# A change to a kernel

A Trainium2 kernel in Tile for eight cores. Each change is traced through the code before it is run; then its result is given, and at the end why.

## The inputs

From the reference program:

~~~python
D_MODEL = 1024
BATCH = 1
SEQ = 256
DEPTH = 2
CHUNK = 64
MEM_LEN = 256
D_MIX = D_MODEL
D_POOL = D_MIX // 4
D_SCONV = (D_MIX - D_POOL) // 2
D_CONF = D_MIX - D_POOL - D_SCONV
POOL_WINDOWS = (2, 4, 8, 16)
N_POOL_GROUPS = len(POOL_WINDOWS)
POOL_GROUP = D_POOL // N_POOL_GROUPS
SCONV_WIDTH = 3
CONF_WIDTH = 31
SPLITS = (D_POOL, D_POOL + D_SCONV, D_POOL + 2 * D_SCONV, D_POOL + 3 * D_SCONV,
          D_POOL + 3 * D_SCONV + D_CONF)
D_IN = D_POOL + 3 * D_SCONV + 2 * D_CONF
N_MEM_HEADS = 4
MEM_HEAD_DIM = D_MODEL // N_MEM_HEADS
D_FF = 2816
N_EXPERTS = 8
TOP_K = 2
D_FF_EXPERT = 3584
N_DENSE = (DEPTH + 1) // 2
N_MOE = DEPTH // 2
EPS = 1e-6
kernel_name = "hybrid_pool_sconv_conformer_moe_trunk"
_drawn_inputs = setup_float32
def setup_float32(seed: int = 0) -> dict:
    key = jax.random.key(0)
    ks = jax.random.split(key, 32)
    def nrm(k, shape, scale):
        return jax.random.normal(k, shape, dtype=jnp.float32) * scale
    def gain(k, shape):
        return 1.0 + 0.1 * jax.random.normal(k, shape, dtype=jnp.float32)
    L = DEPTH
    return {
        'x': nrm(ks[0], (BATCH, SEQ, D_MODEL), 1.0),
        'mem': nrm(ks[1], (BATCH, MEM_LEN, D_MODEL), 1.0),
        'mix_norm_g': gain(ks[2], (L, D_MODEL)),
        'w_in': nrm(ks[3], (L, D_MODEL, D_IN), D_MODEL ** -0.5),
        'pool_w': nrm(ks[4], (L, N_POOL_GROUPS, POOL_GROUP, POOL_GROUP), POOL_GROUP ** -0.5),
        'pool_scale': gain(ks[5], (L, D_POOL)),
        'sconv_w': nrm(ks[6], (L, SCONV_WIDTH, D_SCONV), SCONV_WIDTH ** -0.5),
        'conf_w': nrm(ks[7], (L, CONF_WIDTH, D_CONF), CONF_WIDTH ** -0.5),
        'conf_b': nrm(ks[8], (L, D_CONF), 0.02),
        'conf_ln_g': gain(ks[9], (L, D_CONF)),
        'conf_ln_b': nrm(ks[10], (L, D_CONF), 0.02),
        'group_norm_g': gain(ks[11], (L, D_MIX)),
        'w_out': nrm(ks[12], (L, D_MIX, D_MODEL), D_MIX ** -0.5),
        'mem_norm_g': gain(ks[13], (D_MODEL,)),
        'w_mem_kv': nrm(ks[14], (D_MODEL, 2 * D_MODEL), D_MODEL ** -0.5),
        'xattn_norm_g': gain(ks[15], (L, D_MODEL)),
        'w_q': nrm(ks[16], (L, D_MODEL, D_MODEL), D_MODEL ** -0.5),
        'w_o': nrm(ks[17], (L, D_MODEL, D_MODEL), D_MODEL ** -0.5),
        'ffn_norm_g': gain(ks[18], (L, D_MODEL)),
        'w_gu_dense': nrm(ks[19], (N_DENSE, D_MODEL, 2 * D_FF), D_MODEL ** -0.5),
        'w_down_dense': nrm(ks[20], (N_DENSE, D_FF, D_MODEL), D_FF ** -0.5),
        'w_router': nrm(ks[21], (N_MOE, D_MODEL, N_EXPERTS), D_MODEL ** -0.5),
        'w_gu_moe': nrm(ks[22], (N_MOE, N_EXPERTS, D_MODEL, 2 * D_FF_EXPERT), D_MODEL ** -0.5),
        'w_down_moe': nrm(ks[23], (N_MOE, N_EXPERTS, D_FF_EXPERT, D_MODEL), D_FF_EXPERT ** -0.5),
        'final_norm_g': gain(ks[24], (D_MODEL,)),
    }
def setup_float32(seed=0):
    import zlib
    import numpy as np
    out = dict(_drawn_inputs(seed))
    spreads = {}
    factors = {'xattn_norm_g': 2.779}
    for name, (base, spread) in spreads.items():
        noise = np.random.default_rng([zlib.crc32(name.encode()), seed]).standard_normal(out[name].shape)
        drawn = base * np.exp(spread * noise) if base else spread * noise
        out[name] = __import__('jax').numpy.asarray(drawn.astype(out[name].dtype))
    for name, factor in factors.items():
        out[name] = (out[name] * factor).astype(out[name].dtype)
    return out
def setup_inputs():
    return {k: jnp.asarray(v).astype(jnp.bfloat16) for k, v in setup_float32(0).items()}
~~~

## The kernel

This version passes the check below. Parts that the changes do not touch are left out, as marked.

~~~python
import contextlib
import numpy as np
import concourse.bass as bass
import concourse.tile as tile
from concourse import mybir
BF = mybir.dt.bfloat16
F32 = mybir.dt.float32
ACT = mybir.ActivationFunctionType
ALU = mybir.AluOpType
AX = mybir.AxisListType
G8 = [list(range(8))]
M8 = ("core_a", "core_b", "hbm")
EPS = 1e-6
D, T = 1024, 256
FF = 2816
FE = 3584
KB = 1024
WINDOW = 6
S_FEW, S_MANY = 88, 112
S_MORE = ((112, 128), (240, 16))
def input_shard_spec():
    return {
# ... lines 23 to 35 left out
NJ = 416
NCB = NJ + 128 + 128 + 256 + 2
def _consts_bf():
    ident = np.zeros((128, NJ), np.float32)
    ident[:, 160:288] = np.eye(128)
    tri = np.triu(np.ones((128, 128), np.float32), 1)
    ones = np.ones((128, 128), np.float32)
    iota = np.tile(np.arange(256, dtype=np.float32)[None, :], (128, 1))
    ind1 = np.zeros((128, 2), np.float32)
    ind1[64:96, 0] = 1.0
    ind1[0:48, 1] = 1.0
    return np.concatenate([ident, tri, ones, iota, ind1], axis=1)
def _pool_mats():
    m = np.zeros((4, 128, 2, 256), np.float32)
    for g, w in enumerate((2, 4, 8, 16)):
        a = np.zeros((256, 256), np.float32)
        for t in range(256):
            lo = max(0, t - w + 1)
            a[lo:t + 1, t] = 1.0 / min(t + 1, w)
            a[t, t] -= 1.0
        m[g] = a.reshape(2, 128, 256).transpose(1, 0, 2)
    return m
def kernel(tc, ins, outs):
# ... lines 59 to 63 left out
    ET = mybir.EngineType
    with tc.sbuf_pool(name="pp", bufs=1) as pp, tc.sbuf_pool(name="big", bufs=1) as big, \
            tc.psum_pool(name="ps", bufs=5) as psp, \
            tc.manual_schedule(engines={ET.PE, ET.Activation, ET.DVE}), contextlib.ExitStack() as stack:
        V, A, PE, P_ = nc.vector, nc.scalar, nc.tensor, nc.gpsimd
        tt, stt, ts = V.tensor_tensor, V.scalar_tensor_tensor, V.tensor_scalar
        act, mm = A.activation, PE.matmul
        def ps(shape, dt=F32, name="ps"):
            return psp.tile(shape, dt, name=name, tag="ps", bufs=5)
        def pl_(shape, dt=F32, name="pl"):
            return psp.tile(shape, dt, name=name, tag="lg", bufs=2)
        class Region:
            def __init__(self, base, size):
                self.base, self.size, self.cur = base, size, 0
            def reset(self, cur=0):
                self.cur = cur
            def __call__(self, shape, dt, name):
                n = int(np.prod(shape[1:])) * (4 if dt == F32 else 2)
                n = (n + 31) // 32 * 32
                assert self.cur + n <= self.size, (name, self.cur, n, self.size)
                t = big.tile(shape, dt, name=name, offset=self.base + self.cur)
                self.cur += n
                return t
        RA = Region(0, 80 * KB)
        RD = Region(112 * KB, 40 * KB)
        W = Region(152 * KB, 16 * KB)
        A.preload_act_table_set("natural_log_exp_and_others")
        CB = pp.tile([128, NCB - NJ], BF, name="CB")
        IDT = pp.tile([128, NJ], BF, name="IDT")
        CF = pp.tile([128, 2], F32, name="CF")
        V.memset(CF[:, 0:1], EPS)
        V.memset(CF[:, 1:2], -float(np.log(16.0)))
        ident, tri, ones = IDT[:, 160:288], CB[:, 0:128], CB[:, 128:256]
        iota, ind1 = CB[:, 256:512], CB[0:96, 512:514]
# ... lines 98 to 100 left out
        wmp = psp.tile([128, 512], F32, name="wmp", tag="wm", bufs=1)
        def warm(n, w=None):
            w = CB[:, 0:512] if w is None else w
            for _ in range(n):
                mm(wmp[:], w[:, 0:128], w, start=True, stop=True)
        bulk = []
        win = [WINDOW]
        def wrow(dst, src):
            i = nc.sync.dma_start(dst, src)
            if len(bulk) >= WINDOW + 8:
                tc.add_manual_dep(i.ins, bulk[-win[0]].ins.name,
                                  mybir.DependencyInfo(mybir.DependencyClass.Sync, mybir.DependencyReason.DATA),
                                  reason="bounds the bytes queued ahead of an exchange")
            bulk.append(i)
# ... lines 115 to 118 left out
        VR = RA([64, 128], BF, "VR")
        VA = RA([8, 128], BF, "VA")
        CW = RA([62, 384], BF, "CW")
        CFB = [R([1, 384], BF, f"CFB{l}") for l, R in ((0, RA), (1, RD))]
# ... lines 123 to 127 left out
        xalls = [pp.tile([128, 8, 288], BF, name=f"xall{i}") for i in range(2)]
        for t in xalls:
            V.memset(t[:, :, 0:32], 0.0)
        rx0 = pp.tile([128, 8, 256], BF, name="rx0")
        rx1 = pp.tile([128, 8, 256], BF, name="rx1")
        S8s = [pp.tile([128, 8, 2], F32, name=f"S8{i}") for i in range(2)]
        S16 = pp.tile([128, 8, 4], F32, name="S16")
        yc_all = pp.tile([128, 8, 96], BF, name="yc_all")
# ... lines 136 to 143 left out
        def vrow(key, ap, n, c0=0, w=128, eng=None, at=None):
            r = nrow[0] if at is None else at
            (eng or P_).dma_start(VR[r:r + n, c0:c0 + w], ap)
            if at is None:
                rows[key] = r
                nrow[0] += n
# ... lines 150 to 163 left out
        def load_wc(l, R):
            w = ins["w_in"][l, :, :].rearrange("(k p) c -> p k c", p=128)
            Wc[l] = []
            for k2 in range(4):
                t = R([128, 2, 768], BF, f"wc{l}{k2}")
                if l == 0:
                    wrow(t[:], w[:, 2 * k2:2 * k2 + 2, 1408:2176])
                else:
                    for i in range(2):
                        wrow(t[:, i, :], w[:, 2 * k2 + i, 1408:2176])
                Wc[l].append(t)
        def load_wab(l, R):
            w = ins["w_in"][l, :, :].rearrange("(k p) c -> p k c", p=128)
            Wab[l] = R([128, 8, 144], BF, f"wab{l}")
            for i, base in enumerate((256, 640, 1024)):
                wrow(Wab[l][:, :, 48 * i:48 * i + 48], w[:, :, bass.ds(sp_pid * 48 + base, 48)])
            Wp[l] = R([128, 8, 64], BF, f"wp{l}")
            wrow(Wp[l][:], w[:, :, bass.ds((sp_pid // 2) * 64, 64)])
            PW[l] = R([64, 32], BF, f"pw{l}")
            wrow(PW[l][:], ins["pool_w"][l, 0, :, :])
        def load_out(l, R):
            wo = ins["w_out"][l, :, :]
            Woc[l] = R([128, 3, 128], BF, f"woc{l}")
            wrow(Woc[l][:], wo[640:1024, :].rearrange("(k p) c -> p k c", p=128))
            Woab[l] = R([96, 8, 128], BF, f"woab{l}")
            wrow(Woab[l][0:48, :, :], wo[256:640, :].rearrange("(r p) c -> p r c", p=48))
            wrow(Woab[l][64:96, :, :], wo[0:256, :].rearrange("(r p) c -> p r c", p=32))
        def load_attn(l, R):
            Wq[l] = R([128, 8, 256], BF, f"wq{l}")
            for k in range(0, 8, 2):
                wrow(Wq[l][:, k:k + 2, :], ins["w_q"][l, k * 128:(k + 2) * 128, :].rearrange("(k p) c -> p k c", p=128))
            Wo[l] = R([128, 8, 128], BF, f"wo{l}")
            for k in range(0, 8, 4):
                wrow(Wo[l][:, k:k + 4, :], ins["w_o"][l, k * 128:(k + 4) * 128, :].rearrange("(k p) c -> p k c", p=128))
# ... lines 198 to 200 left out
        dv_half = V.snap(dv_pid % 2)
# ... lines 202 to 211 left out
        PM = RD([128, 2, 256], BF, "PM")
# ... lines 213 to 239 left out
        wrt = pp.tile([128, 8, 9], BF, name="wrt")
# ... lines 241 to 245 left out
        GW, DW = {}, {}
        SLOT = {0: 5, 1: 6, 2: 0, 3: 1, 4: 2, 5: 3, 6: 4}
        def load_gu(j):
            t = big.tile([128, 2, 8, 512], BF, name=f"gw{j}", offset=SLOT[j] * 16 * KB)
            for b in range(2):
                for k in range(8):
                    wrow(t[:, b, k, :], wgu[:, k, b * FE + j * 512:b * FE + (j + 1) * 512])
            GW[j] = t
        def load_dn(j):
            t = big.tile([128, 4, D], BF, name=f"dw{j}", offset=(112 + 8 * j) * KB)
            for i in range(4):
                for h in range(2):
                    wrow(t[:, i, h * 512:(h + 1) * 512], wdn[:, 4 * j + i, h * 512:(h + 1) * 512])
            DW[j] = t
        win[0] = WINDOW
        load_gu(0)
        load_gu(1)
        def rsqrt(dst, src, n):
            act(dst, src, ACT.Ln, bias=epsc[0:src.shape[0], :], scale=1.0 / n)
            act(dst, dst, ACT.Exp, scale=-0.5)
        def sigmoid_of(dst, src):
            act(dst, src, ACT.Exp, scale=-1.0)
            act(dst, dst, ACT.Ln, bias=1.0)
            act(dst, dst, ACT.Exp, scale=-1.0)
        def send(dst, src, pat, a2a=False):
            sem = sems.pop(0)
            inc = cc.remote_dma_broadcast_einops(dst, src, remote_sem=sem, **{"rearrange" if a2a else "repeat": pat})
            return sem, inc, dst
        def recv(*tokens):
            for sem, inc, dst in tokens:
                cc.wait_inc(sem, inc, acquire=[dst])
        def rms_stats(src, o):
            ss = pp.tile([128, 2], F32, name="ss", bufs=2)
            act(o[:, 0, :], src[:, 0, :], ACT.Square, accum_out=ss[:, 0:1])
            stt(o[:, 1, :], src[:, 1, :], 1.0, src[:, 1, :], ALU.mult, ALU.mult, accum_out=ss[:, 1:2])
            rr = pp.tile([128, 2], F32, name="rr", bufs=2)
            rsqrt(rr[:], ss[:], D)
            return rr
        def transpose_gain(src, dst_fn, gfn, k2, both=True):
            p = ps([128, 2, 256], BF)
            for kk in range(2):
                for n in range(2):
                    k = 2 * k2 + kk
                    PE.transpose(p[:, kk, n * 128:(n + 1) * 128], src[:, n, k * 128:(k + 1) * 128], ident)
            ts(dst_fn(2 * k2), p[:, 0, :], gfn(2 * k2), None, ALU.mult)
            if both:
                act(dst_fn(2 * k2 + 1), p[:, 1, :], ACT.Copy, scale=gfn(2 * k2 + 1))
            else:
                ts(dst_fn(2 * k2 + 1), p[:, 1, :], gfn(2 * k2 + 1), None, ALU.mult)
        VT = pp.tile([128, 64], F32, name="VT")
        def vec(key, i=0, n=1):
            return VT[:, rows[key] + i:rows[key] + i + n]
        warm(6, wz[:])
        rr0 = rms_stats(xt, xn)
        g0 = pp.tile([128, 8], F32, name="g0")
# ... lines 301 to 316 left out
        xres = pp.tile([128, T], F32, name="xres")
        xgp = pp.tile([128, T], F32, name="xgp")
        def late_small():
            p = ps([128, 64], BF)
            PE.transpose(p[:], VR[:], IDT[0:64, 160:224])
            V.tensor_copy(VT[:], p[:])
            p = ps([128, 256], BF)
            for n in range(2):
                PE.transpose(p[:, n * 128:(n + 1) * 128], xres0[:, n, :], ident)
            A.copy(xres[:], p[:])
        KT = RD([128, 2, 256], BF, "KT")
        Vm = RD([128, 2, 256], BF, "Vm")
        def mem_pieces():
            mn = big.tile([128, D], BF, name="mn", offset=0)
            mT = big.tile([128, 8, 256], BF, name="mT", offset=4 * KB)
            ms = pp.tile([128, 2], F32, name="ms")
            rm = pp.tile([128, 2], F32, name="rm")
            kp, vp = [None], [None]
            def stats(n):
                act(mn[:], memt[:, n, :], ACT.Square, accum_out=ms[:, n:n + 1])
            def tr(k2):
                transpose_gain(memt, lambda k: mT[:, k, :], lambda k: vec("memg", k), k2, False)
            def k_mm(j):
                if j == 0:
                    kp[0] = ps([128, 2, 256])
                for k in range(8):
                    mm(kp[0][:, j, :], wkv[:, k, j * 128:(j + 1) * 128], mT[:, k, :], start=(k == 0), stop=(k == 7))
            def k_out():
                rsqrt(rm[:], ms[:], D)
                p = ps([128, 256])
                row_of(p, hilo(rm[:], 2), 128)
                r = pp.tile([128, 256], F32, name="rmr", tag="me")
                A.copy(r[:], p[:])
                for j in range(2):
                    tt(KT[:, j, :], kp[0][:, j, :], r[:], ALU.mult)
            def v_mm(j):
                p = ps([128, 256])
                for k in range(8):
                    mm(p[:], mT[:, k, j * 128:(j + 1) * 128], wkv[:, k, 256:512], start=(k == 0), stop=(k == 7))
                act(Vm[:, j, :], p[:], ACT.Copy, scale=rm[:, j:j + 1])
            return stats, tr, k_mm, k_out, v_mm
        nx = [0]
        def prep_x(gv):
            ts(xgp[:], xres[:], gv, None, ALU.mult)
        def send_x(dp, gv, wn=7):
            xall, S8 = xalls[nx[0] % 2], S8s[nx[0] % 2]
            nx[0] += 1
            xg = pp.tile([128, T], BF, name="xg", tag="xg")
# ... lines 365 to 367 left out
            sq = pp.tile([128, 2, 256], BF, name="sq", tag="dgs")[:, 0, :]
# ... lines 369 to 373 left out
            s1 = pp.tile([128, 2], F32, name="s1")
# ... lines 375 to 378 left out
        def s_sum(S8):
            ss = pp.tile([128, 2], F32, name="ssum2", bufs=2)
            V.tensor_reduce(ss[:], S8[:].rearrange("p r n -> p n r"), AX.X, ALU.add)
            return ss
        def hilo(c, n):
            h = pp.tile([128, 2, 4], BF, name="hl", bufs=2)
            V.tensor_copy(h[:, 0, 0:n], c)
            tt(h[:, 1, 0:n], c, h[:, 0, 0:n], ALU.subtract)
            return h[:, :, 0:n]
        def row_of(p, h, M):
            n = h.shape[2]
            for v in range(2):
                for i in range(n):
                    mm(p[:, i * 128:(i + 1) * 128], h[:, v, i:i + 1].broadcast_to([128, M]), ident,
                       start=(v == 0 and i == 0), stop=(v == 1), skip_group_check=True)
        def r_tok(S8):
            rt = pp.tile([128, 2], F32, name="rt", bufs=2)
            rsqrt(rt[:], s_sum(S8)[:], D)
            return rt
        def mixer(l, h, S8, gnext, mem=None):
# ... lines 399 to 402 left out
            def zmm(z, base, k, ct, **kw):
                mm(z[:, ct, 0:62], wc[k // 2][:, k % 2, base + ct * 128:base + (ct + 1) * 128], h[:, k, bass.ds(pe_win, 62)], **kw)
# ... lines 405 to 415 left out
            def zsm(i, k0=0, k1=8):
                if k0 == 0:
                    zs[i] = ps([48, 256], name=f"zs{i}")
                for k in range(k0, k1):
                    mm(zs[i][:], wab[:, k, 48 * i:48 * i + 48], h[:, k, 32:288], start=(k == 0), stop=(k == 7))
# ... lines 421 to 424 left out
            gm = pp.tile([48, 2, 256], F32, name="gm", tag="me")
# ... lines 426 to 468 left out
            def taps(k0, k1):
                win = bass.AP(tensor=hc[:].tensor, offset=hc[:].offset + k0, ap=[hc[:].ap[0], [1, k1 - k0], [62, 3], [1, 32]])
                tt(prod[:, k0:k1, :, :], win, cwx[l][:, k0:k1, :, :], ALU.mult)
            def up_mm():
                for n in range(2):
                    for k in range(8):
                        mm(up[:, n, :], h[:, k, 32 + 128 * n:160 + 128 * n], wp[:, k, :], start=(k == 0), stop=(k == 7))
            def conv(k0, k1):
                if k0 == 0:
                    for ct in range(3):
                        mm(cp[:, ct, :], CFB[l][0:1, ct * 128:(ct + 1) * 128], ones[0:1, 0:32], start=(ct == 0), stop=False, skip_group_check=True)
                for k in range(k0, k1):
                    mm(cp[:], ident, prod[:, k, :, :], start=False, stop=(k == 30), skip_group_check=True)
            KS = ((0, 11), (11, 21), (21, 31))
# ... lines 483 to 510 left out
            def pool_mm():
                for n in range(2):
                    mm(pl[:], ut[:, n, :], PM[:, n, :], start=(n == 0), stop=(n == 1))
# ... lines 514 to 534 left out
            def colsum(i):
                for j in range(3):
                    for ct in range(3):
                        mm(vp[:, i, j, :], ones, cq[:, ct, :], start=(ct == 0), stop=(ct == 2))
# ... lines 539 to 543 left out
            def scale_yab():
                ts(yab[:], yraw[:], vec("gnab", l)[0:96, :], None, ALU.mult)
                return send(rx0[0:96, :, :], yab[:], "R p f -> S p R f")
            def norm_c():
                tt(cs[:], cs[:], rs_[:], ALU.mult)
                tt(cs[:], cs[:], b3(vec("lnb", 3 * l, 3)), ALU.add)
                ts(s2g[:], cs[:], -44.0, None, ALU.max)
            def group_stats():
                p = ps([128, 2, 2])
                for n in range(2):
                    mm(p[:, n, :], ysq[:, n * 128:(n + 1) * 128], ind1, start=True, stop=True)
                s2 = W([128, 2, 2], F32, "s2")
                for i, m in enumerate((256, 384)):
                    ts(s2[:, i, :], p[:, :, i], 1.0 / m, None, ALU.mult)
                return send(S16[:], s2[:].rearrange("p a b -> p (a b)"), "R p f -> S p R f")
            def scale_out():
                for ct in range(3):
                    ts(Woc[l][:, ct, :], Woc[l][:, ct, :], vec("gnc", 3 * l + ct), None, ALU.mult)
                prep_x(gnext)
# ... lines 563 to 596 left out
            colsum(1)
            rsqrt(rs_[:], vp[:, 1, :, :], 384)
            ycb = W([128, 3, 32], BF, "ycb")
            tt(ycb[:], cs[:], rs_[:], ALU.mult)
            recv(tab)
            if l:
                recv(tS)
            tyc = send(yc_all[:], ycb[:].rearrange("p a b -> p (a b)"), "R p f -> S p R f")
            if mem:
                mem[2](0)
            pa = ps([128, 2, 256])
            for i, (lo, hi) in enumerate(((64, 96), (0, 48))):
                for r in range(8):
                    mm(pa[:, i, :], Woab[l][lo:hi, r, :], rx0[lo:hi, r, :], start=(r == 0 and i == 0), stop=(r == 7), skip_group_check=True)
            if not l:
                recv(tS)
            sab = W([128, 4], F32, "sab")
            V.tensor_reduce(sab[:], S16[:].rearrange("p r n -> p n r"), AX.X, ALU.add)
            rsqrt(sab[:], sab[:], 1)
            p2 = ps([128, 512])
            row_of(p2, hilo(sab[:], 4), 128)
            rab = pp.tile([128, 2, 256], F32, name="rab", tag="me")
            rbb = pp.tile([128, 2, 256], BF, name="rbb", tag="dgs")
            for i in range(2):
                A.copy(rab[:, i, :], p2[:, i * 256:(i + 1) * 256])
                tt(rbb[:, i, :], pa[:, i, :], rab[:, i, :], ALU.mult)
            if mem:
                mem[0](0)
            recv(tyc)
            ycv = yc_all[:].rearrange("p r (c t) -> p r c t", c=3)
            dp = pl_([128, 256], name="dp")
            for i in range(2):
                mm(dp[:], ident, rbb[:, i, :], start=(i == 0), stop=False, skip_group_check=True)
            for ct in range(3):
                mm(dp[:].rearrange("p (r t) -> p r t", r=8), Woc[l][:, ct, :], ycv[:, :, ct, :], start=False, stop=(ct == 2), skip_group_check=True)
            return dp
        def attention(l, xall, S8, gnext, mid=None):
            qp = [ps([128, 128]) for _ in range(2)]
            qT = W([128, 2, 128], BF, "qT")
            for j in range(2):
                for k in range(8):
                    mm(qp[j][:], Wq[l][:, k, j * 128:(j + 1) * 128], xall[:, k, bass.ds(pe_half + 32, 128)], start=(k == 0), stop=(k == 7))
            V.tensor_copy(qT[:, 0, :], qp[0][:])
            A.copy(qT[:, 1, :], qp[1][:])
            ss = s_sum(S8)
            rsc = W([128, 1], F32, "rsc")
            V.tensor_copy(rsc[:], ss[:, bass.ds(dv_half, 1)])
            act(rsc[:], rsc[:], ACT.Ln, bias=epsc, scale=1.0 / D)
            act(rsc[:], rsc[:], ACT.Exp, scale=-0.5, bias=CF[:, 1:2])
            sp_ = ps([128, 256])
            for j in range(2):
                mm(sp_[:], qT[:, j, :], KT[:, j, :], start=(j == 0), stop=(j == 1))
            mx = W([128, 1], F32, "mx")
            V.tensor_reduce(mx[:], sp_[:], AX.X, ALU.max)
            nb = W([128, 1], F32, "nb")
            stt(nb[:], mx[:], -1.0, rsc[:], ALU.mult, ALU.mult)
            E = W([128, 256], BF, "E")
            ssum = W([128, 1], F32, "ssum")
            act(E[:], sp_[:], ACT.Exp, bias=nb[:], scale=rsc[:], accum_out=ssum[:])
            if mid:
                mid()
            else:
                warm(2)
            ri = W([128, 1], F32, "ri")
            V.reciprocal(ri[:], ssum[:])
            dgr = W([128, 128], BF, "dgr")
            ts(dgr[:], ident, ri[:], None, ALU.mult)
            pt = [ps([128, 128]) for _ in range(2)]
            pT = W([128, 2, 128], BF, "pT")
            for j in range(2):
                mm(pt[j][:], E[:, j * 128:(j + 1) * 128], dgr[:], start=True, stop=True)
            V.tensor_copy(pT[:, 0, :], pt[0][:])
            A.copy(pT[:, 1, :], pt[1][:])
            op = [ps([128, 128]) for _ in range(2)]
            for j in range(2):
# ... lines 672 to 674 left out
            V.tensor_copy(oT[:, 0, :], op[0][:])
            A.copy(oT[:, 1, :], op[1][:])
            to = send(rx1[:], oT[:].rearrange("p a b -> p (a b)"), "R p f -> S p R f")
            prep_x(gnext)
            warm(11)
            recv(to)
            ov = rx1[:].rearrange("p (h n) (j t) -> p h n j t", n=2, j=2)
            dp = pl_([128, 256], name="dp")
            for hd in range(4):
                for j in range(2):
                    mm(dp[:].rearrange("p (n t) -> p n t", n=2), Wo[l][:, 2 * hd + j, :], ov[:, hd, :, j, :],
                       start=(hd == 0 and j == 0), stop=(hd == 3 and j == 1))
            return dp
        def reduce_scatter(trs, gnext, n=11):
            prep_x(gnext)
            warm(n)
            recv(trs)
            dp = pl_([128, 256], name="dp")
            for r in range(8):
                mm(dp[:], ident, rx0[:, r, :], start=(r == 0), stop=(r == 7))
            return dp
        def ffn_dense(xall, S8, gnext):
# ... lines 697 to 702 left out
            PJ = (128, 128, 96)
            def zmm(b, j, z, k0=0, k1=8):
                for k in range(k0, k1):
                    mm(z[0:PJ[j], :], wgd[:, k, b * 352 + j * 128:b * 352 + j * 128 + PJ[j]], xall[:, k, 32:288], start=(k == 0), stop=(k == 7))
                return z
            zg = [zmm(0, 0, ps([128, 256])), ps([128, 256])]
            zmm(0, 1, zg[1], 0, 4)
            p = pl_([128, 256], name="rbp")
            rt = r_tok(S8)
            A.copy(g[:, 0, :], zg[0][:])
            row_of(p, hilo(rt[:], 2), 128)
            rb = pp.tile([128, 256], F32, name="rbf", tag="me")
            A.copy(rb[:], p[:])
            zmm(0, 1, zg[1], 4, 8)
            zg.append(zmm(0, 2, ps([128, 256])))
            zu = [zmm(1, j, ps([128, 256]) if j < 2 else pl_([128, 256], name="zu2")) for j in range(3)]
            def gate(j):
                M = PJ[j]
                if j == 0:
                    tt(g[:, 0, :], g[:, 0, :], p[:], ALU.mult)
                else:
                    tt(g[0:M, j, :], zg[j][0:M, :], rb[0:M, :], ALU.mult)
                ts(gb[0:M, j, :], g[0:M, j, :], -44.0, None, ALU.max)
                act(e[0:M, j, :], gb[0:M, j, :], ACT.Exp, scale=-1.0)
                act(e[0:M, j, :], e[0:M, j, :], ACT.Ln, bias=1.0)
                act(eb[0:M, j, :], e[0:M, j, :], ACT.Exp, scale=-1.0)
            def mult(j):
                M = PJ[j]
                tt(gb[0:M, j, :], gb[0:M, j, :], rbb[0:M, :], ALU.mult)
                tt(gb[0:M, j, :], gb[0:M, j, :], eb[0:M, j, :], ALU.mult)
                tt(actT[0:M, j, :], zu[j][0:M, :], gb[0:M, j, :], ALU.mult)
# ... lines 734 to 741 left out
            def down(m, js):
                if m not in pd:
                    pd[m] = ps([128, 256])
                for j in js:
                    mm(pd[m][:], wdd[0:PJ[j], j, m * 128:(m + 1) * 128], actT[0:PJ[j], j, :], start=(j == 0), stop=(j == 2))
            for m in range(4):
                down(m, (0, 1))
            for m in range(8):
                down(m, (2,) if m < 4 else (0, 1, 2))
                p = pd[m]
                if m % 2:
                    A.copy(pt8[:, m, :], p[:])
                else:
                    V.tensor_copy(pt8[:, m, :], p[:])
            return reduce_scatter(send(rx0[:], pt8[:], "R p S f -> S p R f", a2a=True), gnext)
        def moe(xall, S8):
            lp = ps([128, 2, 16])
            for n in range(2):
                for k in range(8):
                    mm(lp[:, n, 0:9], xall[:, k, 32 + n * 128:160 + n * 128], wrt[:, k, :], start=(k == 0), stop=(k == 7))
            tps = []
            for n in range(2):
                p = [ps([128, 512], BF) for _ in range(2)]
                for k in (4, 5, 6, 7, 0, 1, 2, 3):
                    PE.transpose(p[k // 4][:, (k % 4) * 128:(k % 4 + 1) * 128], xall[:, k, 32 + n * 128:160 + n * 128], ident)
                tps.append(p)
            rt = pp.tile([128, 2], F32, name="rt", bufs=2)
            rsqrt(rt[:], s_sum(S8)[:], D)
            lg = pp.tile([128, 2, 9], F32, name="lg")
            m8 = pp.tile([128, 2, 8], F32, name="m8")
            msk = W([128, 2], BF, "msk")
            mskf = pp.tile([128, 2], F32, name="mskf")
            for n in range(2):
                ts(lg[:, n, :], lp[:, n, 0:9], rt[:, n:n + 1], None, ALU.mult)
                V.max(m8[:, n, :], lg[:, n, 0:8])
            tt(msk[:], lg[:, :, 8], m8[:, :, 1], ALU.is_ge)
            warm(5)
            xtok = W([128, 2, D], BF, "xtok")
            for n in range(2):
                act(xtok[:, n, 512:], tps[n][1][:], ACT.Copy, scale=rt[:, n:n + 1])
            pp_ = ps([128, 4])
            mm(pp_[:, 0:1], tri, msk[:, 0:1], start=True, stop=True)
            mm(pp_[:, 1:2], tri, msk[:, 1:2], start=True, stop=False)
            mm(pp_[:, 1:2], ones, msk[:, 0:1], start=False, stop=True)
            cp_ = pl_([1, 8])
            msk8 = pp.tile([128, 2, 8], BF, name="msk8")
            for n in range(2):
                ts(msk8[:, n, :], lg[:, n, 0:8], m8[:, n, 1:2], None, ALU.is_ge)
            for n in range(2):
                mm(cp_[:], ones[:, 0:1], msk8[:, n, :], start=(n == 0), stop=(n == 1))
            warm(3)
            tt(mskf[:], lg[:, :, 8], m8[:, :, 1], ALU.is_ge)
            ts(xtok[:, 0, 0:512], tps[0][0][:], rt[:, 0:1], None, ALU.mult)
            pos = pp.tile([128, 2], F32, name="pos")
            V.tensor_copy(pos[:], pp_[:, 0:2])
            cnt = pp.tile([1, 1], mybir.dt.int32, name="cnt")
            S = S_MANY
            P = pp.tile([128, 2, 128], BF, name="P", tag="P")
            Pg = pp.tile([128, 2, 128], BF, name="Pg")
            for n in range(2):
                ts(P[:, n, 0:S], iota[:, 0:S], pos[:, n:n + 1], mskf[:, n:n + 1], ALU.is_equal, ALU.mult)
            ts(xtok[:, 1, 0:512], tps[1][0][:], rt[:, 1:2], None, ALU.mult)
            cmx = pp.tile([1, 1], F32, name="cmx")
            V.tensor_reduce(cmx[:], cp_[:], AX.X, ALU.max)
            V.tensor_copy(cnt[:], cmx[:])
            load_dn(5)
            load_dn(6)
            hg = pp.tile([128, 8, 128], BF, name="hg")
            for k4 in range(2):
                p = ps([128, 4, S])
                for kk in range(4):
                    k = 4 * k4 + kk
                    for n in range(2):
                        mm(p[:, kk, :], xtok[:, n, k * 128:(k + 1) * 128], P[:, n, 0:S], start=(n == 0), stop=(n == 1))
                if k4:
                    A.copy(hg[:, 4 * k4:4 * k4 + 4, 0:S], p[:])
                else:
                    V.tensor_copy(hg[:, 4 * k4:4 * k4 + 4, 0:S], p[:])
            warm(2)
            ee = pp.tile([128, 2, 2], F32, name="ee")
            tt(ee[:, :, 0], m8[:, :, 1], m8[:, :, 0], ALU.subtract)
            tt(ee[:, :, 1], lg[:, :, 8], m8[:, :, 0], ALU.subtract)
            act(ee[:], ee[:], ACT.Exp)
            gate = pp.tile([128, 2], F32, name="gate")
            ts(gate[:], ee[:, :, 0], 1.0, None, ALU.add)
            V.reciprocal(gate[:], gate[:])
            tt(gate[:], gate[:], mskf[:], ALU.mult)
            tt(gate[:], gate[:], ee[:, :, 1], ALU.mult)
            for n in range(2):
                ts(Pg[:, n, 0:S], iota[:, 0:S], pos[:, n:n + 1], gate[:, n:n + 1], ALU.is_equal, ALU.mult)
            PgT = pp.tile([128, 2, 128], BF, name="PgT")
            acts = [pp.tile([128, 4, S_MANY], BF, name=f"act{j}") for j in range(7)]
            yT = hg
            y = pp.tile([128, D], BF, name="y")
            pt8 = rx1
            def gate_up(hgt, S, mid=None):
                for j in range(7):
                    gp = ps([128, 4, S])
                    up = ps([128, 4, S])
                    for b, z in ((0, gp), (1, up)):
                        for i4 in range(4):
                            for k in range(8):
                                mm(z[:, i4, :], GW[j][:, b, k, i4 * 128:(i4 + 1) * 128], hgt[:, k, 0:S], start=(k == 0), stop=(k == 7))
                    g = pp.tile([128, 4, S_MANY], BF, name="mg", tag="mg")
                    ts(g[:, :, 0:S], gp[:], -44.0, None, ALU.max)
                    e = pp.tile([128, 4, 128], F32, name="me", tag="me")
                    sigmoid_of(e[:, :, 0:S], g[:, :, 0:S])
                    tt(g[:, :, 0:S], up[:], g[:, :, 0:S], ALU.mult)
                    tt(acts[j][:, :, 0:S], g[:, :, 0:S], e[:, :, 0:S], ALU.mult)
                    if j == 1 and mid:
                        mid()
            def gate_T(S):
                pgt = ps([128, 2, 128], BF)
                for n in range(2):
                    PE.transpose(pgt[0:S, n, :], Pg[:, n, 0:S], ident)
                A.copy(PgT[0:S, :, :], pgt[0:S, :, :])
            def combine(y, S, add):
                for m in range(8):
                    p = ps([128, 256])
                    mm(p[:], y[0:S, m * 128:(m + 1) * 128], PgT[0:S, :, :].rearrange("s n t -> s (n t)"), start=True, stop=True)
                    if add:
                        tt(pt8[:, m, :], pt8[:, m, :], p[:], ALU.add)
                    elif m % 2:
                        A.copy(pt8[:, m, :], p[:])
                    else:
                        V.tensor_copy(pt8[:, m, :], p[:])
            def body(S):
                gate_up(hg, S, lambda: gate_T(S))
                yp = [pl_([128, 4, S], name=f"yp{h}") for h in range(2)]
                for f in range(28):
                    for m in range(8):
                        mm(yp[m // 4][:, m % 4, :], DW[f // 4][:, f % 4, m * 128:(m + 1) * 128], acts[f // 4][:, f % 4, 0:S], start=(f == 0 and m % 4 == 0), stop=(f == 27), skip_group_check=True)
                V.tensor_copy(yT[:, 0:4, 0:S], yp[0][:])
                A.copy(yT[:, 4:8, 0:S], yp[1][:])
                first = send(S16[:], m8[:, 0, 0:4], "R p f -> S p R f")
                yq = [ps([128, 512], BF) for _ in range(2)]
                for m in range(8):
                    PE.transpose(yq[m // 4][0:S, (m % 4) * 128:(m % 4 + 1) * 128], yT[:, m, 0:S], ident)
                V.tensor_copy(y[0:S, 0:512], yq[0][0:S, :])
                A.copy(y[0:S, 512:], yq[1][0:S, :])
                combine(y, S, False)
                return first
            def more():
                buf = yc_all[:].rearrange("p a b -> p (a b)")
                xk = buf[:, 0:256].rearrange("p (n d) -> p n d", n=2)
                aT = buf[:, 256:768].rearrange("p (i s) -> p i s", i=4)
                for s0, w in S_MORE:
                    for n in range(2):
                        ts(P[:, n, 0:w], iota[:, s0:s0 + w], pos[:, n:n + 1], mskf[:, n:n + 1], ALU.is_equal, ALU.mult)
                        ts(Pg[:, n, 0:w], iota[:, s0:s0 + w], pos[:, n:n + 1], gate[:, n:n + 1], ALU.is_equal, ALU.mult)
                    gate_T(w)
                    for k in range(8):
                        p = ps([128, 2, 128], BF)
                        for n in range(2):
                            PE.transpose(p[:, n, :], xall[:, k, 32 + n * 128:160 + n * 128], ident)
                        for n in range(2):
                            ts(xk[:, n, :], p[:, n, :], rt[:, n:n + 1], None, ALU.mult)
                        p = ps([128, 128])
                        for n in range(2):
                            mm(p[:, 0:w], xk[:, n, :], P[:, n, 0:w], start=(n == 0), stop=(n == 1))
                        V.tensor_copy(yT[:, k, 0:w], p[:, 0:w])
                    yp = [pl_([128, 512], name=f"yp{h}") for h in range(2)]
                    for j in range(7):
                        z = [ps([128, 512]) for _ in range(2)]
                        for b in range(2):
                            for k in range(8):
                                mm(z[b][0:w, :], yT[:, k, 0:w], GW[j][:, b, k, :], start=(k == 0), stop=(k == 7))
                        g = y[0:w, 0:512]
                        ts(g, z[0][0:w, :], -44.0, None, ALU.max)
                        e = pp.tile([128, 512], F32, name="me", tag="me")
                        sigmoid_of(e[0:w, :], g)
                        tt(g, z[1][0:w, :], g, ALU.mult)
                        tt(g, g, e[0:w, :], ALU.mult)
                        p = ps([128, 4, 128], BF)
                        for i in range(4):
                            PE.transpose(p[:, i, 0:w], y[0:w, i * 128:(i + 1) * 128], IDT[0:w, 160:160 + w])
                        V.tensor_copy(aT[:, :, 0:w], p[:, :, 0:w])
                        for i in range(4):
                            for h in range(2):
                                mm(yp[h][0:w, :], aT[:, i, 0:w], DW[j][:, i, h * 512:(h + 1) * 512],
                                   start=(j == 0 and i == 0), stop=(j == 6 and i == 3))
                    for h in range(2):
                        V.tensor_copy(y[0:w, h * 512:(h + 1) * 512], yp[h][0:w, :])
                    combine(y, w, True)
            n_tok = nc.values_load(cnt[0:1, 0:1], min_val=0, max_val=256)
            with tc.If(n_tok <= S_FEW, preferred_fallthrough_block=True) as few:
# ... lines 928 to 934 left out
        def finish(pt8, first):
# ... lines 936 to 945 left out
            rt = pp.tile([128, 2], F32, name="rt", bufs=2)
# ... lines 947 to 954 left out
        xall, S8 = send_x(dp[:], vec("xag", 0), 0)
# ... lines 956 to 965 left out
        xall, S8 = send_x(dp[:], vec("ffg", 0))
# ... lines 967 to 970 left out
        xall, S8 = send_x(dp[:], vec("mixg1"))
        W.reset()
        dp = mixer(1, xall, S8, vec("xag", 1))
        xall, S8 = send_x(dp[:], vec("xag", 1))
# ... lines 975 to 978 left out
        xall, S8 = send_x(dp[:], vec("ffg", 1))
# ... lines 980 to 982 left out
~~~

## The check

Each version is built for the chip and then run in the instruction-level simulator with its race detector on. The run must end, and the outputs must be finite and agree with the reference within bounds. A version can fail by a data race, a semaphore race, a deadlock, NaN or inf, wrong values, a read of memory that it has not written, or a refusal by the build. The simulator fills memory that was never written with NaN and refuses most reads of bytes that still belong to an earlier tile. Tile gives a tile its slot at its first write; tiles of one tag take their slots in the order in which the code first writes them, while other ready work may be reordered; a deadlock over slots is found when the kernel is built.

## Change 1, to the kernel above

~~~diff
--- before.py
+++ after.py
@@ -638,9 +638,8 @@
                     mm(qp[j][:], Wq[l][:, k, j * 128:(j + 1) * 128], xall[:, k, bass.ds(pe_half + 32, 128)], start=(k == 0), stop=(k == 7))
             V.tensor_copy(qT[:, 0, :], qp[0][:])
             A.copy(qT[:, 1, :], qp[1][:])
-            ss = s_sum(S8)
             rsc = W([128, 1], F32, "rsc")
-            V.tensor_copy(rsc[:], ss[:, bass.ds(dv_half, 1)])
+            V.tensor_reduce(rsc[:], S8[:, :, bass.ds(dv_half, 1)].rearrange("p r n -> p n r"), AX.X, ALU.add)
             act(rsc[:], rsc[:], ACT.Ln, bias=epsc, scale=1.0 / D)
             act(rsc[:], rsc[:], ACT.Exp, scale=-0.5, bias=CF[:, 1:2])
             sp_ = ps([128, 256])
@@ -648,15 +647,17 @@
                 mm(sp_[:], qT[:, j, :], KT[:, j, :], start=(j == 0), stop=(j == 1))
             mx = W([128, 1], F32, "mx")
             V.tensor_reduce(mx[:], sp_[:], AX.X, ALU.max)
+            nrsc = W([128, 1], F32, "nrsc")
+            ts(nrsc[:], rsc[:], -1.0, None, ALU.mult)
             nb = W([128, 1], F32, "nb")
-            stt(nb[:], mx[:], -1.0, rsc[:], ALU.mult, ALU.mult)
+            tt(nb[:], mx[:], nrsc[:], ALU.mult)
             E = W([128, 256], BF, "E")
             ssum = W([128, 1], F32, "ssum")
             act(E[:], sp_[:], ACT.Exp, bias=nb[:], scale=rsc[:], accum_out=ssum[:])
             if mid:
                 mid()
             else:
-                warm(2)
+                warm(7)
             ri = W([128, 1], F32, "ri")
             V.reciprocal(ri[:], ssum[:])
             dgr = W([128, 128], BF, "dgr")
@@ -676,7 +677,7 @@
             A.copy(oT[:, 1, :], op[1][:])
             to = send(rx1[:], oT[:].rearrange("p a b -> p (a b)"), "R p f -> S p R f")
             prep_x(gnext)
-            warm(11)
+            warm(10)
             recv(to)
             ov = rx1[:].rearrange("p (h n) (j t) -> p h n j t", n=2, j=2)
             dp = pl_([128, 256], name="dp")
@@ -759,69 +760,81 @@
             for n in range(2):
                 for k in range(8):
                     mm(lp[:, n, 0:9], xall[:, k, 32 + n * 128:160 + n * 128], wrt[:, k, :], start=(k == 0), stop=(k == 7))
-            tps = []
-            for n in range(2):
-                p = [ps([128, 512], BF) for _ in range(2)]
-                for k in (4, 5, 6, 7, 0, 1, 2, 3):
-                    PE.transpose(p[k // 4][:, (k % 4) * 128:(k % 4 + 1) * 128], xall[:, k, 32 + n * 128:160 + n * 128], ident)
-                tps.append(p)
-            rt = pp.tile([128, 2], F32, name="rt", bufs=2)
-            rsqrt(rt[:], s_sum(S8)[:], D)
             lg = pp.tile([128, 2, 9], F32, name="lg")
             m8 = pp.tile([128, 2, 8], F32, name="m8")
             msk = W([128, 2], BF, "msk")
             mskf = pp.tile([128, 2], F32, name="mskf")
+            V.tensor_copy(lg[:], lp[:, :, 0:9])
             for n in range(2):
-                ts(lg[:, n, :], lp[:, n, 0:9], rt[:, n:n + 1], None, ALU.mult)
                 V.max(m8[:, n, :], lg[:, n, 0:8])
             tt(msk[:], lg[:, :, 8], m8[:, :, 1], ALU.is_ge)
-            warm(5)
+            tt(mskf[:], lg[:, :, 8], m8[:, :, 1], ALU.is_ge)
             xtok = W([128, 2, D], BF, "xtok")
-            for n in range(2):
-                act(xtok[:, n, 512:], tps[n][1][:], ACT.Copy, scale=rt[:, n:n + 1])
-            pp_ = ps([128, 4])
+            S = S_MANY
+            P = pp.tile([128, 2, 128], BF, name="P", tag="P")
+            Pg = pp.tile([128, 2, 128], BF, name="Pg")
+            pos = pp.tile([128, 2], F32, name="pos")
+            msk8 = pp.tile([128, 2, 8], BF, name="msk8")
+            rt = pp.tile([128, 2], F32, name="rt", bufs=2)
+            tps = [[None, None], [None, None]]
+            def tok(n, h):
+                p = tps[n][h] = ps([128, 512], BF)
+                for k in range(4):
+                    PE.transpose(p[:, k * 128:(k + 1) * 128], xall[:, 4 * h + k, 32 + n * 128:160 + n * 128], ident)
+            tok(0, 1)
+            tok(0, 0)
+            pp_ = pl_([128, 4])
             mm(pp_[:, 0:1], tri, msk[:, 0:1], start=True, stop=True)
             mm(pp_[:, 1:2], tri, msk[:, 1:2], start=True, stop=False)
             mm(pp_[:, 1:2], ones, msk[:, 0:1], start=False, stop=True)
+            tok(1, 1)
+            tok(1, 0)
+            A.copy(xtok[:, 0, 512:], tps[0][1][:])
+            V.tensor_copy(pos[:], pp_[:, 0:2])
+            for n in range(2):
+                ts(P[:, n, 0:S], iota[:, 0:S], pos[:, n:n + 1], mskf[:, n:n + 1], ALU.is_equal, ALU.mult)
+            ss = s_sum(S8)
+            A.copy(xtok[:, 1, 512:], tps[1][1][:])
+            V.tensor_copy(xtok[:, 0, 0:512], tps[0][0][:])
+            rsqrt(rt[:], ss[:], D)
+            V.tensor_copy(xtok[:, 1, 0:512], tps[1][0][:])
+            warm(2)
+            load_dn(5)
+            load_dn(6)
+            hg = pp.tile([128, 8, 128], BF, name="hg")
+            hp = {}
+            def gather(h):
+                p = hp[h] = ps([128, 4, S])
+                for kk in range(4):
+                    k = 4 * h + kk
+                    for n in range(2):
+                        mm(p[:, kk, :], xtok[:, n, k * 128:(k + 1) * 128], P[:, n, 0:S], start=(n == 0), stop=(n == 1))
+            gather(1)
+            hl = hilo(rt[:], 2)
+            rp = pl_([128, S])
+            for v in range(2):
+                for n in range(2):
+                    mm(rp[:], hl[:, v, n:n + 1].broadcast_to([128, 128]), P[:, n, 0:S], start=(v == 0 and n == 0), stop=(v == 1 and n == 1))
+            gather(0)
+            rs = W([128, 128], F32, "rs_tok")
+            A.copy(rs[:, 0:S], rp[:])
+            for h in (1, 0):
+                tt(hg[:, 4 * h:4 * h + 4, 0:S], hp[h][:], rs[:, 0:S].unsqueeze(1).broadcast_to([128, 4, S]), ALU.mult)
+            cnt = pp.tile([1, 1], mybir.dt.int32, name="cnt")
             cp_ = pl_([1, 8])
-            msk8 = pp.tile([128, 2, 8], BF, name="msk8")
             for n in range(2):
                 ts(msk8[:, n, :], lg[:, n, 0:8], m8[:, n, 1:2], None, ALU.is_ge)
             for n in range(2):
                 mm(cp_[:], ones[:, 0:1], msk8[:, n, :], start=(n == 0), stop=(n == 1))
-            warm(3)
-            tt(mskf[:], lg[:, :, 8], m8[:, :, 1], ALU.is_ge)
-            ts(xtok[:, 0, 0:512], tps[0][0][:], rt[:, 0:1], None, ALU.mult)
-            pos = pp.tile([128, 2], F32, name="pos")
-            V.tensor_copy(pos[:], pp_[:, 0:2])
-            cnt = pp.tile([1, 1], mybir.dt.int32, name="cnt")
-            S = S_MANY
-            P = pp.tile([128, 2, 128], BF, name="P", tag="P")
-            Pg = pp.tile([128, 2, 128], BF, name="Pg")
-            for n in range(2):
-                ts(P[:, n, 0:S], iota[:, 0:S], pos[:, n:n + 1], mskf[:, n:n + 1], ALU.is_equal, ALU.mult)
-            ts(xtok[:, 1, 0:512], tps[1][0][:], rt[:, 1:2], None, ALU.mult)
             cmx = pp.tile([1, 1], F32, name="cmx")
             V.tensor_reduce(cmx[:], cp_[:], AX.X, ALU.max)
             V.tensor_copy(cnt[:], cmx[:])
-            load_dn(5)
-            load_dn(6)
-            hg = pp.tile([128, 8, 128], BF, name="hg")
-            for k4 in range(2):
-                p = ps([128, 4, S])
-                for kk in range(4):
-                    k = 4 * k4 + kk
-                    for n in range(2):
-                        mm(p[:, kk, :], xtok[:, n, k * 128:(k + 1) * 128], P[:, n, 0:S], start=(n == 0), stop=(n == 1))
-                if k4:
-                    A.copy(hg[:, 4 * k4:4 * k4 + 4, 0:S], p[:])
-                else:
-                    V.tensor_copy(hg[:, 4 * k4:4 * k4 + 4, 0:S], p[:])
             warm(2)
             ee = pp.tile([128, 2, 2], F32, name="ee")
             tt(ee[:, :, 0], m8[:, :, 1], m8[:, :, 0], ALU.subtract)
             tt(ee[:, :, 1], lg[:, :, 8], m8[:, :, 0], ALU.subtract)
-            act(ee[:], ee[:], ACT.Exp)
+            for n in range(2):
+                act(ee[:, n, :], ee[:, n, :], ACT.Exp, scale=rt[:, n:n + 1])
             gate = pp.tile([128, 2], F32, name="gate")
             ts(gate[:], ee[:, :, 0], 1.0, None, ALU.add)
             V.reciprocal(gate[:], gate[:])
@@ -840,8 +853,8 @@
                     up = ps([128, 4, S])
                     for b, z in ((0, gp), (1, up)):
                         for i4 in range(4):
-                            for k in range(8):
-                                mm(z[:, i4, :], GW[j][:, b, k, i4 * 128:(i4 + 1) * 128], hgt[:, k, 0:S], start=(k == 0), stop=(k == 7))
+                            for k in (4, 5, 6, 7, 0, 1, 2, 3):
+                                mm(z[:, i4, :], GW[j][:, b, k, i4 * 128:(i4 + 1) * 128], hgt[:, k, 0:S], start=(k == 4), stop=(k == 3))
                     g = pp.tile([128, 4, S_MANY], BF, name="mg", tag="mg")
                     ts(g[:, :, 0:S], gp[:], -44.0, None, ALU.max)
                     e = pp.tile([128, 4, 128], F32, name="me", tag="me")
@@ -855,8 +868,8 @@
                 for n in range(2):
                     PE.transpose(pgt[0:S, n, :], Pg[:, n, 0:S], ident)
                 A.copy(PgT[0:S, :, :], pgt[0:S, :, :])
-            def combine(y, S, add):
-                for m in range(8):
+            def combine(y, S, add, ms=range(8)):
+                for m in ms:
                     p = ps([128, 256])
                     mm(p[:], y[0:S, m * 128:(m + 1) * 128], PgT[0:S, :, :].rearrange("s n t -> s (n t)"), start=True, stop=True)
                     if add:
@@ -866,20 +879,29 @@
                     else:
                         V.tensor_copy(pt8[:, m, :], p[:])
             def body(S):
+                def to_tok(h):
+                    yq = ps([128, 512], BF)
+                    for m in range(4):
+                        PE.transpose(yq[0:S, m * 128:(m + 1) * 128], yT[:, 4 * h + m, 0:S], ident)
+                    V.tensor_copy(y[0:S, h * 512:(h + 1) * 512], yq[0:S, :])
                 gate_up(hg, S, lambda: gate_T(S))
-                yp = [pl_([128, 4, S], name=f"yp{h}") for h in range(2)]
-                for f in range(28):
-                    for m in range(8):
-                        mm(yp[m // 4][:, m % 4, :], DW[f // 4][:, f % 4, m * 128:(m + 1) * 128], acts[f // 4][:, f % 4, 0:S], start=(f == 0 and m % 4 == 0), stop=(f == 27), skip_group_check=True)
-                V.tensor_copy(yT[:, 0:4, 0:S], yp[0][:])
-                A.copy(yT[:, 4:8, 0:S], yp[1][:])
-                first = send(S16[:], m8[:, 0, 0:4], "R p f -> S p R f")
-                yq = [ps([128, 512], BF) for _ in range(2)]
-                for m in range(8):
-                    PE.transpose(yq[m // 4][0:S, (m % 4) * 128:(m % 4 + 1) * 128], yT[:, m, 0:S], ident)
-                V.tensor_copy(y[0:S, 0:512], yq[0][0:S, :])
-                A.copy(y[0:S, 512:], yq[1][0:S, :])
-                combine(y, S, False)
+                first = None
+                for h in range(2):
+                    yp = pl_([128, 4, S], name=f"yp{h}")
+                    for f in range(28):
+                        for m in range(4):
+                            mm(yp[:, m, :], DW[f // 4][:, f % 4, (4 * h + m) * 128:(4 * h + m + 1) * 128], acts[f // 4][:, f % 4, 0:S], start=(f == 0 and m == 0), stop=(f == 27), skip_group_check=True)
+                        if h and f == 6:
+                            to_tok(0)
+                        if h and f == 14:
+                            combine(y, S, False, range(4))
+                    if h:
+                        A.copy(yT[:, 4:8, 0:S], yp[:])
+                    else:
+                        V.tensor_copy(yT[:, 0:4, 0:S], yp[:])
+                        first = send(S16[:], m8[:, 0, 0:4], "R p f -> S p R f")
+                to_tok(1)
+                combine(y, S, False, range(4, 8))
                 return first
             def more():
                 buf = yc_all[:].rearrange("p a b -> p (a b)")
~~~

### Trace

1. The diff, hunk by hunk.
 - Attention, first hunk: `s_sum` and a dynamic copy become one DVE reduce of `S8[:, :, bass.ds(dv_half, 1)]` into `rsc`.
 - Attention, second hunk: new W tile `nrsc` (32 B); `nb` comes from `tt`; `warm(2)` becomes `warm(7)`, and a later `warm(11)` becomes `warm(10)`.
 - moe, front: `lg` holds raw logits; `xtok` holds unscaled tokens; `pp_` moves from tag "ps" to "lg"; new "lg" tile `rp`; new W tile `rs_tok` (512 B); `hg` is scaled during evacuation; the Exp takes `scale=rt`.
 - `gate_up`: k order 4..7, 0..3 with matching flags.
 - `combine` gains `ms`; `body` splits down-projection into two halves with `to_tok` and half a `combine` inside.

2. The attention reduce. S8 is [128, 8, 2]; the slice is [128, 8, 1], rearranged to [128, 1, 8], reduced over X into [128, 1]. The sum covers the same eight sources that `s_sum` added for the chosen half. `dv_half` is snapped on V and used on V. `rsc` is then put through Ln and Exp on ACT, as before.

3. `nrsc`: written by DVE from `rsc` after ACT's Exp, a tracked dependency. nb = mx * (-rsc), the same product as before. All operands are [128, 1] fp32, SBUF. No concern here.

4. Does dropping the scale from the logits change the top two? `rt` is exp(-0.5 ln(...)), positive, one per token, so the order of the eight logits and the `is_ge` comparison are unchanged. Column 8 is still compared with m8 from the same matmuls. The gate needs scaled differences: `act(ee[:, n, :], ee[:, n, :], ACT.Exp, scale=rt[:, n:n + 1])` gives exp(rt*(l - m0)), which equals the old value. `m8` also feeds `send(S16[:], m8[:, 0, 0:4], ...)`; what `finish` does with those bytes is left out, so nothing rests on it.

5. Are the gathered tokens scaled correctly? `rp[m, s]` = sum over v, n and tokens t of hl[t, v, n] * P[t, n, s]. P is one-hot in slot s, so every row m holds the hi + lo parts of rt for that slot's token. The flags open at v=0, n=0 and close at v=1, n=1 over one region. An empty slot gives 0 in both `hp` and `rs`, so hg is 0. `tt(hg, hp, rs)` has one PSUM input and one SBUF input, which fits the Trainium skill's rule that a VectorE instruction takes at most one tensor input from PSUM. `rt` is still what `more()` multiplies by. That holds numerically.

6. PSUM slots of tag "ps" (5). lp, tok(0,1), tok(0,0), tok(1,1), tok(1,0) fill five. gather(1) is the sixth and takes lp's slot, freed by `V.tensor_copy(lg[:], lp[:, :, 0:9])`. gather(0) is the seventh and takes tok(0,1)'s, freed by the first `A.copy(xtok...)`. `hp` is 4*112*4 = 1792 B, inside a bank. Tag "lg" (2): pp_, rp, then cp_, which needs pp_ freed by the `pos` copy, earlier on DVE. No circle.

7. Engine orders, since PE, ACT and DVE keep code order. DVE: lg, max, msk, mskf, pos, P, s_sum, two xtok halves, hl, hg, msk8, cmx, cnt. ACT: two xtok halves, rsqrt, rs. PE: lp, tok pairs with the pp_ matmuls between, warm, gather(1), rp, gather(0), cp_. hl waits for rsqrt, which waits for s_sum; rp waits for hl; rs waits for rp; hg waits for rs and both gathers. Every wait points backwards in code.

8. `pp_` accumulation. Column 0 is complete before column 1's start clears the bank's bits; the `ones` matmul then adds to column 1. Transposes between groups go to other banks.

9. `rs_tok` and the DW loads. W covers 152–168 KB. `load_dn(5)` has offset (112+40) = 152 KB and `load_dn(6)` has 160 KB, 8 KB each, so together they cover all of W. In code the loads stand before `rs = W(...)`. Question: can DW take rs's bytes first? Then rs would wait for DW's release, which follows `body`, which needs hg, which needs rs: a deadlock.

10. Test of step 9. The tiles have different tags, so code order does not bind their first writes; the slot goes to whichever writes first. DW5's or DW6's write cannot come while `xtok`, in the same region, is live, and xtok lives until gather(0). `wrow` chains each of these DMAs to the sixth before it, so DW6's first load waits for a DW5 load. rs is written by ACT once `rp` is done, and `rp` precedes gather(0) on PE. Thus `A.copy(rs[:, 0:S], rp[:])` can be ready before xtok is released. The chain also places DW5 behind other weight loads, whose calls are in unprinted lines. No printed line forces rs first, so a slot deadlock stays possible, but the natural order is the safe one. If rs is first, DW waits for its release after the `hg` multiplies.

11. W size grows by 32 + 512 B; the mixer's and attention's totals are partly left out, so no sum can be formed.

12. `gate_up`: start at k=4, stop at k=3, the order 4,5,6,7,0,1,2,3 begins and ends there. gather(1) fills k 4..7, and hg is written half by half. Correct.

13. `body`. h=0: yp0 accumulates 28*4 matmuls, only f=0, m=0 has start; it clears the bank's bits, and m=1..3 then overwrite clear columns. DVE copies to yT[:, 0:4]. yT is hg; all gate_up reads precede it on PE. h=1: yp1 takes the other "lg" slot; at f=6 `to_tok(0)` transposes yT 0..3 into a "ps" bank and writes y[0:S, 0:512]; at f=14 `combine(..., range(4))` reads y columns 0..511 and PgT, written at j == 1 in gate_up. The ACT copies for odd m do not depend on yp1's end. After f=27, yT[:, 4:8], `to_tok(1)`, then m 4..7. All eight pt8 rows are written once.

14. `first` is sent once, still from m8 to S16, so one semaphore is popped per body. S16's last printed use is in the mixer, before this. `msk8`, `cmx` and `cnt` moved later but still precede `nc.values_load(cnt...)`.

15. Weighing. Numerics, PSUM slots, flags and engine orders close. The riskiest new access is the write of `rs_tok` in bytes that DW5 or DW6 will own; the line that most nearly closes it is the `rp` matmul standing before `gather(0)`, which keeps xtok live when rs is first written. A build deadlock over those bytes is the main alternative. The forecast is a pass, with moderate confidence.

Verdict before the run: it passes the check (chance of passing: 62 in 100).

### Result

The version deadlocked.

~~~text
concourse.bass_interp.DeadlockException: Deadlock detected!
Tile rs_tok_1736 (needed by I-1737, InstTensorCopy from kernel.py::820) is waiting for a slot of tag 'offset=159776 bytes=512 bufs=1 align_bytes=32' of pool 'big' (bufs=1); live tiles on the bytes of that tag's free slots: dw5_1691.
If tiles on the same bytes must be live at the same time, give one of them other bytes, for example with offset= or a larger ring window.
Core 0, ins I-1738, InstTensorTensor from kernel.py::822 deadlocked waiting for instruction I-1737, InstTensorCopy from kernel.py::820 to complete in instruction I-1738
Core 0, ins I-1739, InstTensorTensor from kernel.py::822 deadlocked waiting for instruction I-1737, InstTensorCopy from kernel.py::820 to complete in instruction I-1739
Core 0, ins I-1739, InstTensorTensor from kernel.py::822 deadlocked waiting for instruction I-1738, InstTensorTensor from kernel.py::822 to start in instruction I-1739
Core 0, ins I-1742, InstTensorScalarPtr from kernel.py::826 deadlocked waiting for instruction I-1739, InstTensorTensor from kernel.py::822 to start in instruction I-1742
Core 0, ins I-1743, InstTensorScalarPtr from kernel.py::826 deadlocked waiting for instruction I-1742, InstTensorScalarPtr from kernel.py::826 to start in instruction I-1743
Core 0, ins I-1744, InstMatmult from kernel.py::828 deadlocked waiting for instruction I-1742, InstTensorScalarPtr from kernel.py::826 to complete in instruction I-1744
Core 0, ins I-1745, InstMatmult from kernel.py::828 deadlocked waiting for instruction I-1743, InstTensorScalarPtr from kernel.py::826 to complete in instruction I-1745
Core 0, ins I-1745, InstMatmult from kernel.py::828 deadlocked waiting for instruction I-1744, InstMatmult from kernel.py::828 to start in instruction I-1745
Core 0, ins I-1747, InstTensorReduce from kernel.py::830 deadlocked waiting for instruction I-1745, InstMatmult from kernel.py::828 to complete in instruction I-1747
[cut]
~~~

## Trying a fix

Step 9 found it. `rs` needs 512 bytes at 159776, inside `dw5` (155648 to 163840). Offset tiles that overlap keep first writes in program order, so `rs` waits for `dw5`'s last use in `body`, behind `hg`. The new `rs = W(...)` after `load_dn(5)` set it off.

~~~diff
--- before.py
+++ after.py
@@ -800,6 +800,4 @@
             V.tensor_copy(xtok[:, 1, 0:512], tps[1][0][:])
             warm(2)
-            load_dn(5)
-            load_dn(6)
             hg = pp.tile([128, 8, 128], BF, name="hg")
             hp = {}
@@ -821,4 +819,6 @@
             for h in (1, 0):
                 tt(hg[:, 4 * h:4 * h + 4, 0:S], hp[h][:], rs[:, 0:S].unsqueeze(1).broadcast_to([128, 4, S]), ALU.mult)
+            load_dn(5)
+            load_dn(6)
             cnt = pp.tile([1, 1], mybir.dt.int32, name="cnt")
             cp_ = pl_([1, 8])
~~~

Both loads now follow the write of `rs` and the two multiplies that read it, so `dw5` waits for `rs` and no circle remains. No byte is added, and the order of the `wrow` calls stays the same. The moved loads still precede `body`. The remaining risk is a second fault that the first one hid, in the split down-projection or in left-out lines of `finish`; the printed PSUM slots and engine orders close, so a pass is likely. Chance of passing: 80 in 100.

The patched version passed the check.

The pass confirms that the loads' place before `rs` was the fault. The patch cures the build deadlock without taking back any part of the change; the patched version was not run on a chip. It gives up letting `dw5` start once `xtok` is released, since `dw5` now waits for the multiplies that read `rs`. `load_dn(6)` keeps its place behind `load_dn(5)`; no run tested its move alone. No other printed place needs mending.

## Why change 1 failed

The rule comes from Tile's source: of tiles placed by offset that overlap, the first writes keep program order, and each waits for the last use of the tiles written earlier on its bytes. Before the change, no `W` tile in the printed part of `moe` is first written after the `load_dn` calls, so no `W` tile there waited for a weight tile that `body` reads.

On a chip. The build stops while the instructions are being ordered, so no program exists and nothing reaches a chip.

The trace in hindsight. Step 9 asked the right question; step 10 closed it wrongly with "the natural order is the safe one". Its premise, "code order does not bind their first writes", is false for tiles placed by offset that overlap. That the copy into `rs` "can be ready" before `xtok` is released does not put it ahead of a load coded before it.

Step 15 rested on the same point: `rp` before `gather(0)` orders two groups of matmuls on PE and cannot reverse the order of `dw5` and `rs`. Step 7's "Every wait points backwards in code" left out slot waits: that of `rs` on `dw5` points forward into `body`.

Step 10 also had `xtok` holding `dw6` back. With the offset that the message prints, `xtok` ends at 159776, `rs` ends at 160288 and `dw6` starts at 163840, so of the two weight tiles only `dw5` shares bytes with `xtok` or `rs`. The patched version showed no second fault.

To carry over. When a change adds a scratch tile at a fixed offset, list every tile sharing those bytes and compare the code position of the first writes. If any use of an overlapping tile whose first write is coded earlier needs the scratch, expect a slot deadlock, however early the scratch's write could be ready.
